# A change to a kernel

A Trainium2 kernel in Tile for eight cores. Each change is traced through the code before it is run; then its result is given, and at the end why.

## The inputs

From the reference program:

~~~python
D_MODEL = 1024
BATCH = 1
SEQ = 1024
DEPTH = 1
HEAD_DIM = 64
ROT_DIM = HEAD_DIM // 4
ROPE_THETA = 500000.0
NSA_HEADS = 8
NSA_KV_GROUPS = 2
NSA_HPG = NSA_HEADS // NSA_KV_GROUPS
CMP_BLOCK = 32
CMP_STRIDE = 16
CMP_HIDDEN = 256
SLC_BLOCK = 64
SLC_TOPK = 16
WINDOW = 512
NSA_QBLOCK = 64
FORCED_SCORE = 1e4
HGRN_HEADS = 4
HGRN_DK = 64
HGRN_DV = 64
HGRN_CHUNK = 64
MEM_HEADS = 4
MEM_TOKENS = 256
NSA_WIDTH = NSA_HEADS * HEAD_DIM
NSA_KV_WIDTH = NSA_KV_GROUPS * HEAD_DIM
HGRN_WIDTH = HGRN_HEADS * HGRN_DK
MEM_WIDTH = MEM_HEADS * HEAD_DIM
MIX_WIDTH = NSA_WIDTH + HGRN_WIDTH + MEM_WIDTH
IN_SIZES = (NSA_WIDTH, NSA_KV_WIDTH, NSA_KV_WIDTH, NSA_KV_WIDTH, NSA_KV_WIDTH, NSA_KV_WIDTH, NSA_KV_WIDTH,
            3 * NSA_HEADS, HGRN_WIDTH, HGRN_WIDTH, HGRN_WIDTH, HGRN_WIDTH, MEM_WIDTH)
IN_WIDTH = sum(IN_SIZES)
D_FF = 2816
EPS = 1e-6
MASK_VALUE = -1e30
kernel_name = "hybrid_nsa_hgrn2_memory_macaron"
~~~

The reference program's inputs, by name, type and shape, before any split over the cores:

~~~text
x: bfloat16 [1, 1024, 1024]
mem: bfloat16 [1, 256, 1024]
ffn1_norm: bfloat16 [1, 1024]
ffn1_w_gate: bfloat16 [1, 1024, 2816]
ffn1_w_up: bfloat16 [1, 1024, 2816]
ffn1_w_down: bfloat16 [1, 2816, 1024]
mix_norm: bfloat16 [1, 1024]
w_in: bfloat16 [1, 1024, 2584]
w_out: bfloat16 [1, 1024, 1024]
nsa_q_norm: bfloat16 [1, 64]
nsa_k_norm: bfloat16 [1, 64]
cmp_pos_k: bfloat16 [1, 32, 64]
cmp_w1_k: bfloat16 [1, 2048, 256]
cmp_w2_k: bfloat16 [1, 256, 64]
cmp_pos_v: bfloat16 [1, 32, 64]
cmp_w1_v: bfloat16 [1, 2048, 256]
cmp_w2_v: bfloat16 [1, 256, 64]
nsa_out_norm: bfloat16 [1, 512]
hgrn_lb_logits: bfloat16 [2, 256]
hgrn_out_norm: bfloat16 [1, 256]
mem_norm: bfloat16 [1, 1024]
mem_w_k: bfloat16 [1, 1024, 256]
mem_w_v: bfloat16 [1, 1024, 256]
mem_q_norm: bfloat16 [1, 64]
mem_k_norm: bfloat16 [1, 64]
mem_out_norm: bfloat16 [1, 256]
ffn2_norm: bfloat16 [1, 1024]
ffn2_w_gate: bfloat16 [1, 1024, 2816]
ffn2_w_up: bfloat16 [1, 1024, 2816]
ffn2_w_down: bfloat16 [1, 2816, 1024]
~~~

## The kernel

This version passes the check below. Parts that the changes do not touch are left out, as marked.

~~~python
from contextlib import ExitStack
import numpy as np
import ml_dtypes
import concourse.bass as bass
from concourse import mybir
F32 = mybir.dt.float32
F16 = mybir.dt.float16
BF16 = mybir.dt.bfloat16
U16 = mybir.dt.uint16
ACT = mybir.ActivationFunctionType
ALU = mybir.AluOpType
AX = mybir.AxisListType
D = 1024
# ... lines 14 to 18 left out
GROUPS = [list(range(8))]
C_K, C_V, PW1 = 0, 256, 516
C_T, C_S, PW2 = 0, 128, 388
# ... lines 22 to 28 left out
def _consts():
# ... lines 30 to 34 left out
    id16 = np.eye(128, dtype=np.float16)
    pos = np.arange(1024, dtype=np.float32)
# ... lines 37 to 58 left out
    for li, L in enumerate([64, 32, 16]):
# ... lines 60 to 71 left out
def _body(tc, nc, ins, outs, es):
    pid = nc.partition_id()
    C = {k: nc.inline_tensor(v, name="c_" + k) for k, v in _consts().items()}
    cp = es.enter_context(tc.sbuf_pool(name="const", bufs=1))
# ... lines 76 to 79 left out
    V, S, G, T = nc.vector, nc.scalar, nc.gpsimd, nc.tensor
    E_ = mybir.EngineType
    es.enter_context(tc.manual_schedule(engines={E_.PE, E_.Activation, E_.DVE, E_.Pool, E_.SP}))
    def bank(shape, dt=F32):
        return pb.tile(shape, dt, name="bank", tag="bank")
# ... lines 85 to 87 left out
    id16 = fix[:, 0:128].bitcast(F16)
    masks = fix[:, 128:768].bitcast(BF16)
    idb, m_own, m_far, m_ownT, m_farT = [masks[:, j * 128:(j + 1) * 128] for j in range(5)]
# ... lines 91 to 93 left out
    hgain = cp.tile([128, 4, 64], BF16, name="hgains")
# ... lines 95 to 100 left out
    ksa = op.tile([97, 2, 9, 128], F16, name="ksa")
    kwa = op.tile([97, 2, 5, 128], F16, name="kwa")
# ... lines 103 to 119 left out
    for j, nm in enumerate(["mix_norm", "ffn2_norm", "mem_norm"]):
        nc.gpsimd.dma_start(out=vecs[8 * j + 8:8 * j + 16, :], in_=ins[nm][0].rearrange("(a b) -> a b", b=128))
    for r0, n, nm in [(32, 4, "nsa_out_norm"), (36, 2, "hgrn_out_norm"), (38, 2, "mem_out_norm")]:
        nc.gpsimd.dma_start(out=vecs[r0:r0 + n, :], in_=ins[nm][0].rearrange("(a b) -> a b", b=128))
    nc.gpsimd.dma_start(out=vecs[40:44, :], in_=ins["hgrn_lb_logits"][:, :].rearrange("l (a b) -> (l a) b", b=128))
    for j, nm in enumerate(["nsa_q_norm", "nsa_k_norm", "mem_q_norm", "mem_k_norm"]):
# ... lines 126 to 130 left out
    ones = cp.tile([128, 128], F32, name="ones")
# ... lines 132 to 136 left out
        S.activation(dst, ss, ACT.Ln, bias=epsb[:dst.shape[0], 0:1], scale=1.0 / n)
        S.activation(dst, dst, ACT.Exp, scale=-0.5)
# ... lines 139 to 143 left out
        V.tensor_tensor_reduce(out=junk[:, :n], in0=src, in1=src, scale=1.0, scalar=0.0, op0=ALU.mult, op1=ALU.add, accum_out=dst)
# ... lines 145 to 164 left out
    FT = [(0, 128), (128, 128), (256, 96)]
    aT1 = ep.tile([128, 3, 8, 128], F16, name="aT1")
    def up_mm(hf, fi):
        sl = slice(4 * hf, 4 * hf + 4)
        f0, fw = FT[fi]
# ... lines 170 to 174 left out
    def up_act(hf, fi, pg, pu):
        sl = slice(4 * hf, 4 * hf + 4)
        f0, fw = FT[fi]
# ... lines 178 to 199 left out
    def chunk():
        return wp.tile([128, 8, 512], BF16, name="wchunk", tag="wchunk")
# ... lines 202 to 217 left out
    w1, w2, pos = {}, {}, {}
    for a in "kv":
# ... lines 220 to 223 left out
        pos[a] = cp.tile([16, 128], BF16, name="pos" + a)
        nc.sync.dma_start(out=pos[a][:], in_=ins["cmp_pos_" + a][0].rearrange("(k l) d -> k (l d)", l=2))
    w_ig = win_tile(1816, 512)
# ... lines 227 to 235 left out
    qA = op.tile([97, 8, 128], F16, name="qA")
# ... lines 237 to 243 left out
    def scaled_T(src, r, mul, gcol, dst, ks, evac=("V", "A")):
        dg = a2.tile([128, 128], F16, name="dg")
        V.tensor_scalar(dg[:], id16, r, mul, ALU.mult, ALU.mult)
        plain_T(src, dg[:], gcol, dst, ks, evac)
    def plain_T(src, dg, gcol, dst, ks, evac=("V", "A")):
        ks = list(ks)
        for i in range(0, len(ks), 4):
            kk = ks[i:i + 4]
            n = len(kk)
            pt = bank([128, 4, 128])
            for j, k in enumerate(kk):
                T.matmul(pt[:, j, :], src[:, k * 128:(k + 1) * 128], dg, start=True, stop=True)
            if evac[(i // 4) % len(evac)] == "V":
                V.tensor_tensor(dst[:, kk[0]:kk[0] + n, :], pt[:, :n, :], gains[:, gcol + kk[0]:gcol + kk[0] + n].unsqueeze(2).to_broadcast([128, n, 128]), ALU.mult)
            else:
                for j, k in enumerate(kk):
                    S.activation(dst[:, k, :], pt[:, j, :], ACT.Copy, scale=gains[:, gcol + k:gcol + k + 1])
    def proj(wt, w, hT):
        ps = bank([128, 512])
        for k in range(8):
            T.matmul(ps[:, :w], hT[:, k, :], wt[:, k, :w], start=k == 0, stop=k == 7)
        return ps
    def rope_to(dst, src, nh):
        t = a2.tile([128, 2, 8, 16], F32, name="ropet")
        bc = lambda a: a.unsqueeze(1).to_broadcast([128, nh, a.shape[1]])
        V.tensor_tensor(t[:, 0, :nh, :], src[:, :, 0:16], bc(rope[:, 0:16]), ALU.mult)
        V.tensor_tensor(t[:, 1, :nh, 0:8], src[:, :, 8:16], bc(rope[:, 16:24]), ALU.mult)
        V.tensor_tensor(t[:, 1, :nh, 8:16], src[:, :, 0:8], bc(rope[:, 24:32]), ALU.mult)
        V.tensor_tensor(dst[:, :, 0:16], t[:, 0, :nh, :], t[:, 1, :nh, :], ALU.add)
    def head_sq(srcs):
        sq = a2.tile([128, 8, 64], F32, name="sq")
        n = 0
        for s_ in srcs:
            m = s_.shape[1]
            S.activation(sq[:, n:n + m, :], s_, ACT.Square)
            n += m
        return sq[:, :n, :]
    def head_fin(sq):
        n = sq.shape[1]
        ss = a2.tile([128, 8], F32, name="hss", bufs=4)
        V.tensor_reduce(ss[:, :n], sq, AX.X, ALU.add)
        rstd_of(ss[:, :n], ss[:, :n], 64)
        return ss[:, :n]
    def hg(j, n):
        return hgain[:, j:j + 1, :].to_broadcast([128, n, 64])
    def bch(r, n):
        return r.unsqueeze(2).to_broadcast([128, n, 64])
    def sigmoid(dst, src):
        S.activation(dst, src, ACT.Relu, bias=c80[:, 0:1])
        S.activation(dst, dst, ACT.Exp, bias=c80[:, 0:1], scale=-1.0)
        S.activation(dst, dst, ACT.Ln, bias=one1[:, 0:1])
        S.activation(dst, dst, ACT.Exp, scale=-1.0)
# ... lines 296 to 304 left out
    def evac(dst, src):
# ... lines 306 to 310 left out
    def down(c0, w):
        pt = piece(part, c0, w)
        m = 512 // w
        for t in range(0, 8, m):
            po = bank([128, m, w])
# ... lines 316 to 320 left out
        with tc.collective(replica_groups=GROUPS, shared_outs=[rc], sems=1) as cc:
            (recv,) = cc.sems
            inc = cc.remote_dma_broadcast_einops(rc, pt, remote_sem=recv, rearrange="R p S f -> S p R f")
            cc.wait_inc(recv, inc, acquire=[rc])
# ... lines 325 to 339 left out
    for t in range(2):
        scaled_T(memx[:, t, :], ssm[:, t:t + 1], 1.0, 24, memh[:, :, t * 128:(t + 1) * 128], range(8))
    down(*PIECES[1])
    down(*PIECES[2])
    def mem_mm(t):
        pk = bank([128, 2, 4, 64])
        for c, wt in enumerate((w_mk, w_mv)):
# ... lines 347 to 349 left out
    def mem_post(t, pk):
        sq = head_sq([pk[:, 0]])
        S.copy(vm[:, t, :, 0:64], pk[:, 1])
        kmf = a2.tile([128, 4, 64], F32, name="kmf")
        V.tensor_tensor(kmf[:], pk[:, 0], hg(3, 4), ALU.mult)
        rm = head_fin(sq)
        kmn = a2.tile([128, 4, 64], F16, name="kmn")
        V.tensor_tensor(kmn[:], kmf[:], bch(rm, 4), ALU.mult)
        return kmn
    def mem_T(t, kmn):
        ptm = bank([64, 4, 128], F16)
        for h in range(4):
            T.transpose(ptm[:, h, :], kmn[:, h, :], id16)
        S.copy(kmT[:, :, t * 128:(t + 1) * 128], ptm[:])
    lbt = op.tile([128, 4], F32, name="lbt")
# ... lines 365 to 370 stand in the diff
    pk1 = mem_mm(1)
    x1_piece(1, *PIECES[1])
    x1_piece(2, *PIECES[2])
    es1.close()
    ap = es.enter_context(tc.sbuf_pool(name="act", bufs=1, reuse_waits="tile"))
    def sum_rstd(ss, n, d):
        r = a2.tile([128, 1], F32, name="r1")
        V.tensor_reduce(r[:], ss[:, 0:n], AX.X, ALU.add)
        rstd_of(r[:], r[:], d)
        return r
    hT = ap.tile([128, 8, 128], F16, name="hT", tag="hT")
    r1 = sum_rstd(ss1, 3, D)
    mem_T(0, kmn0)
    scaled_T(x1s, r1[:, 0:1], 1.0 / ASC, 8, hT, range(8))
    pay1r = ap.tile([128, PW1], U16, name="pay1")
    pay1 = pay1r[:].bitcast(F16)
    ev1r = ap.tile([128, 12, PW1], U16, name="every1")
    every1 = ev1r[:].bitcast(F16)
    vpay = pay1[:, C_V:C_V + 260].rearrange("p (j d) -> p j d", d=65)
    G.memset(vpay[:, :, 64:65], 1.0)
    G.memset(ev1r[:, 0:4, :], 0)
    ps_kv = proj(w_kv, 512, hT)
# ... lines 393 to 395 left out
    sqk = a2.tile([128, 8, 64], F32, name="sq")
    S.activation(sqk[:, 0:2, :], kv3[:, 4:6, :], ACT.Square)
    V.tensor_tensor(kn[:, :, 0, :], kv3[:, 4:6, :], hg(1, 2), ALU.mult)
    ps_kw = proj(w_kw, 280, hT)
    kw3 = ps_kw[:, 0:256].rearrange("p (h d) -> p h d", d=64)
    krc = ap.tile([128, 4, 64], F16, name="krc")
    rope_to(krc[:, 0:2, :], kv3[:, 0:2, :], 2)
    S.activation(sqk[:, 2:4, :], kw3[:, 0:2, :], ACT.Square)
    V.tensor_tensor(kn[:, :, 1, :], kw3[:, 0:2, :], hg(1, 2), ALU.mult)
    psqf = bank([128, 4, 128])
    for j in range(4):
        for k in range(8):
            T.matmul(psqf[:, j, :], w_qf[:, k, j * 128:(j + 1) * 128], hT[:, k, :], start=k == 0, stop=k == 7)
    rk = head_fin(sqk[:, 0:4, :]).rearrange("p (b g) -> p g b", b=2)
    S.copy(vpay[:, 0:2, 0:64], kv3[:, 6:8, :])
    S.copy(vpay[:, 2:4, 0:64], kw3[:, 2:4, :])
    S.copy(krc[:, 0:2, 16:64], kv3[:, 0:2, 16:64])
    S.copy(krc[:, 2:4, :], kv3[:, 2:4, :])
    knf = kn[:].rearrange("p g b d -> p (g b) d")
    rope_to(knf, knf, 4)
    kr = ap.tile([128, 2, 2, 64], F16, name="kr")
    V.tensor_tensor(kr[:], kn[:], rk.unsqueeze(3).to_broadcast([128, 2, 2, 64]), ALU.mult)
# ... lines 418 to 423 stand in the diff
    V.tensor_copy(kpay, ptk[:])
    with tc.collective(replica_groups=GROUPS, shared_outs=[ev1r[:, 4:12, :]], sems=1) as cc:
# ... lines 426 to 478 stand in the diff
    for ai, a in enumerate("kv"):
        for ht in range(2):
            for ab in range(2):
# ... lines 482 to 558 stand in the diff
    ob = ap.tile([128, 8, 64], F32, name="ob")
    mixh = ap.tile([128, D], F16, name="mixh")
    ssy = ap.tile([128, 2], F32, name="ssy")
    ssn = ap.tile([128, 2], F32, name="ssn")
    mT = ap.tile([128, 8, 128], F16, name="mT")
    def bc4(m):
        return m.unsqueeze(1).to_broadcast([128, 4, 128])
    def masked4(mask, lhs, rhs):
        ps = bank([128, 4, 128])
        T.matmul(ps[:], idb, bc4(mask), start=True, stop=True)
# ... lines 569 to 571 left out
    def mx_own(g):
        ps = masked4(m_own, lambda j: qA[:, g * 4 + j, :], lambda j: ksa[:, g, 0, :])
        V.tensor_reduce(mxs[:, g * 4:g * 4 + 4, 0], ps[:], AX.X, ALU.max)
    def mx_sel(g, j, c):
        h = g * 4 + j
        ps = bank([128, 512])
        T.matmul(ps[:], qA[:, h, :], ksa[:, g, 1 + 4 * c:5 + 4 * c, :], start=True, stop=True)
        V.tensor_reduce(mxs[:, h, 1 + c:2 + c], ps[:], AX.X, ALU.max)
    def mx_far(g):
        ps = masked4(m_far, lambda j: qA[:, g * 4 + j, :], lambda j: kwa[:, g, 4, :])
        V.tensor_reduce(mxw[:, g * 4:g * 4 + 4, 0], ps[:], AX.X, ALU.max)
    def mx_win(g, j):
        h = g * 4 + j
        ps = bank([128, 4, 128])
        T.matmul(ps[:], qA[:, h, :], kwa[:, g, 0:4, :], start=True, stop=True)
        T.matmul(ps[:, 0, :], idb, m_own, start=False, stop=True, skip_group_check=True)
        V.tensor_reduce(mxw[:, h, 1:2], ps[:].rearrange("p a b -> p (a b)"), AX.X, ALU.max)
    def mx_fin(g, br):
        qt, mx = ((qS, mxs), (qW, mxw))[br]
        nm = a2.tile([128, 4], F32, name="nm")
# ... lines 592 to 597 stand in the diff
        S.copy(qt[64:68, g * 4:g * 4 + 4, :], pn[64:68])
    def vsl(g, j):
        if j == 0:
            return vpay[:, g, :]
        return every1[:, 3 + j, C_V + g * 65:C_V + g * 65 + 65]
    def vwn(g, j):
        if j == 0:
            return vpay[:, 2 + g, :]
        return vwin[:, j if j < 4 else 0, g, :]
    def p_score(g, br, j):
        qt, kt = ((qS, ksa), (qW, kwa))[br]
        ps = bank([128, 4, 128])
        mask = m_ownT if j == 0 else (m_farT if (br == 1 and j == 4) else None)
        if mask is not None:
            T.matmul(ps[:], idb, bc4(mask), start=True, stop=False)
        T.matmul(ps[:], kt[:, g, j, :], qt[:, g * 4:g * 4 + 4, :], start=mask is None, stop=True)
        P = a2.tile([128, 4, 128], F16, name="P", bufs=4)
        S.activation(P[:], ps[:], ACT.Exp)
        return P
    def p_val(po, g, br, j, P):
        if j == 0:
            T.matmul(po[:].rearrange("p a b -> p (a b)"), id16, zer[:, 0:260], start=True, stop=True, skip_group_check=True)
        vf = (vsl, vwn)[br]
        nt = (9, 5)[br]
        for h in range(4):
            T.matmul(po[:, h, :], P[:, h, :], vf(g, j), start=False, stop=j == nt - 1, skip_group_check=True)
    def p_fin(po, g, br, last):
        ls = a2.tile([128, 4], F32, name="ls")
        V.reciprocal(ls[:], po[:, :, 64])
        V.tensor_tensor(facs[:, 1 + br, g * 4:g * 4 + 4], ls[:], gates[:, g * 4:g * 4 + 4, 1 + br], ALU.mult)
        ot = a2.tile([128, 4, 64], F32, name="ot")
        V.tensor_tensor(ot[:], po[:, :, 0:64], facs[:, 1 + br, g * 4:g * 4 + 4].unsqueeze(2).to_broadcast([128, 4, 64]), ALU.mult)
        if last:
            dst = mixh[:, g * 256:g * 256 + 256]
            V.tensor_tensor(dst.rearrange("p (h d) -> p h d", d=64), ob[:, g * 4:g * 4 + 4, :], ot[:], ALU.add)
# ... lines 633 to 645 stand in the diff
    def mem_q2(qmn):
        ptm = bank([64, 4, 128], F16)
        for h in range(4):
            T.transpose(ptm[:, h, :], qmn[:, h, :], id16)
        qmT = ap.tile([64, 4, 128], F16, name="qmT")
        S.copy(qmT[:], ptm[:])
        return qmT
    nmm = ap.tile([128, 4], F32, name="nmm")
    pm = ap.tile([128, 4, 256], F16, name="pm")
    def mem_s(hp, qmT):
        psm = bank([128, 2, 256])
        for j in range(2):
            T.matmul(psm[:, j, :], qmT[:, hp * 2 + j, :], kmT[:, hp * 2 + j, :], start=True, stop=True)
# ... lines 659 to 670 stand in the diff
                T.matmul(pom[:, h, :], pmT[:, h * 2 + t, :], vm[:, t, h, :], start=t == 0, stop=t == 1)
        return pom
    def mem_fin(pom):
        rl = ap.tile([128, 4], F32, name="rlm")
        V.reciprocal(rl[:], pom[:, :, 64])
        V.tensor_tensor(mixh[:, 768:1024].rearrange("p (a b) -> p a b", b=64), pom[:, :, 0:64], bch(rl[:], 4), ALU.mult)
        sumsq(ssy[:, 1:2], mixh[:, 768:1024], 256)
        rstd_of(ssy[:, 1:2], ssy[:, 1:2], 256)
    AT = ap.tile([128, 4, 128], BF16, name="AT")
    ATv = AT[:].rearrange("s (p h) t -> s p h t", h=2)
    def hg_z():
        E03 = E[:, 0:3, :]
        V.scalar_tensor_tensor(E03, E03, -1.0, E03, ALU.mult, ALU.min)
        S.activation(E[:, 0:5, :], E[:, 0:5, :], ACT.Exp)
        for li, L in enumerate([64, 32, 16]):
            for half, src in ((0, k2), (1, q2)):
                vw = lambda a: a.rearrange("p (n h l) -> p n h l", h=2, l=L)[:, :, half, :]
                G.tensor_tensor(vw(Z[:, li, :]), vw(E[:, li, :]), vw(src), ALU.mult)
        G.tensor_tensor(Z[:, 3, :], E[:, 3, :], q2, ALU.mult)
        G.tensor_tensor(Z[:, 4, :], E[:, 4, :], k2, ALU.mult)
        G.tensor_tensor(Z[:, 5, :], Ex[:, 0, :], q2, ALU.mult)
    def hg_intra(hh):
        r = slice(hh * 64, hh * 64 + 64)
        pA = bank([128, 2, 128])
        T.matmul(pA[:].rearrange("a b c -> a (b c)"), id16, zer[:, 0:256], start=True, stop=True)
        for p in range(2):
            for li, L in enumerate([64, 32, 16]):
                for n in range(64 // L):
                    s0 = 2 * L * n
# ... lines 700 to 711 left out
    smk = ap.tile([128, 7, 128], F32, name="smk", tag="s4", bufs=1)
    def hg_state():
        decm = ap.tile([128, 8, 2], F32, name="decm")
        G.tensor_tensor(decm[:], sev[:, :, 128:130], svt[:, 0:8].unsqueeze(2).to_broadcast([128, 8, 2]), ALU.mult)
        G.tensor_tensor(decm[:], decm[:], svt[:, 8:16].unsqueeze(2).to_broadcast([128, 8, 2]), ALU.add)
        G.memset(wsuf[:, 6, :], 1.0)
        for r in range(5, -1, -1):
            G.tensor_tensor(wsuf[:, r, :], wsuf[:, r + 1, :], decm[:, r + 1, :], ALU.mult)
        G.tensor_tensor(wsuf[:, 0:7, :], wsuf[:, 0:7, :], svt[:, 0:7].unsqueeze(2).to_broadcast([128, 7, 2]), ALU.mult)
        for p in range(2):
            G.tensor_tensor(smk[:, :, p * 64:p * 64 + 64], sev[:, 0:7, p * 64:p * 64 + 64], wsuf[:, 0:7, p:p + 1].to_broadcast([128, 7, 64]), ALU.mult)
    def hg_state2():
        st = ap.tile([128, 128], F32, name="st")
        V.tensor_reduce(st[:], smk[:].rearrange("p r k -> p k r"), AX.X, ALU.add)
        V.tensor_copy(stb[:].rearrange("p a b -> p (a b)"), st[:])
    oh = ap.tile([128, 4, 64], F32, name="oh", tag="s2", bufs=6)
    def hg_out1():
        poh = bank([128, 4, 64])
        for hd in range(4):
            T.matmul(poh[:, hd, :], AT[:, hd, :], vh[:, hd, :], start=True, stop=True)
        ohi = ap.tile([128, 4, 64], F32, name="ohi", tag="s2", bufs=6)
        pois = []
        for hh in range(2):
            poi = bank([128, 2, 64])
            r = slice(hh * 64, hh * 64 + 64)
            for p in range(2):
                T.matmul(poi[:, p, :], Z[r, 5, p * 128:(p + 1) * 128], stb[r, p, :], start=True, stop=True)
            pois.append(poi)
        for hh in range(2):
            S.copy(ohi[:].rearrange("t (p h) v -> t p h v", h=2)[:, :, hh, :], pois[hh][:])
# ... lines 742 to 748 stand in the diff
    hid16 = ap.tile([128, 2, 4, 64], F16, name="hid16")
    sgh = ap.tile([128, 2, 4, 64], F32, name="sgh", tag="s2", bufs=6)
    def cmp_hid():
        eT = ev2[:, :, C_T:C_T + 128].rearrange("p r (h b j n) -> p r h b j n", h=2, b=2, j=4)
        for ht in range(2):
            hv = hid[:, ht].rearrange("p j (r n) -> p j r n", n=8)
            ea = eT[:, :, ht, 0].rearrange("p r j n -> p j r n")
            eb = eT[:, :, ht, 1].rearrange("p r j n -> p j r n")
            G.tensor_tensor(hv[:, :, :, 0:7], ea[:, :, :, 0:7], eb[:, :, :, 1:8], ALU.add)
            G.tensor_tensor(hv[:, :, 0:7, 7], ea[:, :, 0:7, 7], eb[:, :, 1:8, 0], ALU.add)
            G.tensor_copy(hv[:, :, 7, 7], ea[:, :, 7, 7])
    def cmp_sig():
        sigmoid(sgh[:], hid[:])
        V.tensor_tensor(hid16[:], hid[:], sgh[:], ALU.mult)
    vc = ap.tile([64, 2, 64], F16, name="vc")
    kcT = ap.tile([64, 2, 64], F16, name="kcT")
    def cmp_kv():
        pc = bank([64, 4, 64])
        for j in range(4):
            a = "kv"[j // 2]
            for ht in range(2):
                T.matmul(pc[:, j, :], hid16[:, ht, j, :], w2[a][:, ht, :], start=ht == 0, stop=ht == 1)
        sqc = ap.tile([64, 2, 64], F32, name="sqc", tag="s2", bufs=6)
        S.activation(sqc[:], pc[:, 0:2, :], ACT.Square)
# ... lines 773 to 781 stand in the diff
        ptkc = bank([64, 2, 64], F16)
        for g in range(2):
            T.transpose(ptkc[:, g, :], kcn[:, g, :], id16[0:64, 0:64])
        S.copy(kcT[:], ptkc[:])
    pcs = ap.tile([128, 8, 64], F32, name="pcs", tag="s2", bufs=6)
    pc16 = ap.tile([128, 8, 64], F16, name="pc16")
    lc = ap.tile([128, 8], F32, name="lc")
    def cmp_s():
        psc = bank([128, 8, 64])
        T.matmul(psc[:], idb, cmk[:, 0:64].unsqueeze(1).to_broadcast([128, 8, 64]), start=True, stop=True)
        for h in range(8):
            T.matmul(psc[:, h, :], qA[0:64, h, :], kcT[:, h // 4, :], start=False, stop=True, skip_group_check=True)
        mc = ap.tile([128, 8], F32, name="mc")
        V.tensor_reduce(mc[:], psc[:], AX.X, ALU.max)
        V.tensor_tensor(pcs[:], psc[:], bch(mc[:], 8), ALU.subtract)
# ... lines 797 to 889 stand in the diff
        for i, k in enumerate((6, 7, 4, 5)):
            T.matmul(po[c][:], mT[:, k, :], w_o[c][:, k, :], start=i == 0, stop=False)
    scaled_T(mixh, rn[:, 0:1], 1.0, 32, mT, range(4), evac=("V",))
    x2 = ap.tile([128, D], F32, name="x2", tag="s4")
    x2s = ap.tile([128, D], F16, name="x2s", tag="Z")
    ss2 = ap.tile([128, 2], F32, name="ss2")
    for c in range(2):
        cs = slice(c * 512, c * 512 + 512)
        for k in range(4):
            T.matmul(po[c][:], mT[:, k, :], w_o[c][:, k, :], start=False, stop=k == 3)
        V.tensor_tensor(x2[:, cs], po[c][:], x1[:, cs], ALU.add)
        sumsq(ss2[:, c:c + 1], x2[:, cs], 512)
        V.tensor_scalar(x2s[:, cs], x2[:, cs], ASC, None, ALU.mult)
    hT2 = ap.tile([128, 8, 128], F16, name="hT", tag="hT")
    r2 = sum_rstd(ss2, 2, D)
    scaled_T(x2s, r2[:, 0:1], 1.0 / ASC, 16, hT2, range(8))
    aT2 = ap.tile([128, 22, 128], F16, name="aT2", tag="E")
    ft = 0
    for n, tg, tu in up2:
# ... lines 909 to 917 left out
    for pi, (c0, w) in enumerate([(0, 256), (256, 256), (512, 256), (768, 128), (896, 128)]):
        po = bank([128, 512])
# ... lines 920 to 924 left out
        with tc.collective(replica_groups=GROUPS, shared_outs=[ya], sems=1) as cc:
            (recv,) = cc.sems
            inc = cc.remote_dma_broadcast_einops(ya, yb[:], remote_sem=recv, repeat="R p f -> S p R f")
            cc.wait_inc(recv, inc, acquire=[ya])
# ... lines 929 to 931 left out
~~~

## The check

Each version is built for the chip and then run in the instruction-level simulator with its race detector on. The run must end, and the outputs must be finite and agree with the reference within bounds. A version can fail by a data race, a semaphore race, a deadlock, NaN or inf, wrong values, a read of memory that it has not written, or a refusal by the build. The simulator fills memory that was never written with NaN and refuses most reads of bytes that still belong to an earlier tile. Tile gives a tile its slot at its first write; tiles of one tag take their slots in the order in which the code first writes them, while other ready work may be reordered; a deadlock over slots is found when the kernel is built.

## Change 1, to the kernel above

~~~diff
--- before.py
+++ after.py
@@ -365,6 +365,11 @@
     V.tensor_tensor(lbt[:, 0:2], gains[:, 40:42], gains[:, 42:44], ALU.subtract)
     sigmoid(lbt[:, 0:2], lbt[:, 0:2])
     V.tensor_scalar(lbt[:, 2:4], lbt[:, 0:2], -1.0, 1.0, ALU.mult, ALU.add)
+    ppos = bank([128, 2, 16])
+    for ai, a in enumerate("kv"):
+        T.matmul(ppos[:, ai, :], pos[a][:], idb[:16, :16], start=True, stop=True)
+    posT = op.tile([128, 2, 16], F32, name="posT")
+    S.copy(posT[:], ppos[:])
     pk0 = mem_mm(0)
     kmn0 = mem_post(0, pk0)
     x1_piece(0, *PIECES[0])
@@ -418,6 +423,9 @@
     ptk = bank([128, 2, 128], F16)
     for g in range(2):
         T.transpose(ptk[:, g, :], kr[:, g].rearrange("p b d -> p (b d)"), id16)
+    ptc = bank([64, 4, 128], F16)
+    for j in range(4):
+        T.transpose(ptc[:, j, :], krc[:, j, :], id16)
     ps_qa = proj(w_qa, 512, hT)
     qa3 = ps_qa[:].rearrange("p (h d) -> p h d", d=64)
     kpay = pay1[:, C_K:C_K + 256].rearrange("p (g t) -> p g t", g=2)
@@ -426,53 +434,27 @@
         (recv,) = cc.sems
         inc = cc.remote_dma_broadcast_einops(ev1r[:, 4:12, :], pay1r[:], remote_sem=recv, repeat="R p f -> S p R f")
         cc.wait_inc(recv, inc, acquire=[ev1r[:, 4:12, :]])
+    kcab = ap.tile([128, 2, 4, 64], F16, name="kcab")
+    pev = ptc[:].rearrange("p j (n l two) -> p j n l two", l=8, two=2)
+    for ab in range(2):
+        for ai in range(2):
+            for e in range(2):
+                r = slice(64 * e, 64 * e + 64)
+                V.tensor_tensor(kcab[r, ab, 2 * ai:2 * ai + 2, :].rearrange("p j (n l) -> p j n l", l=8),
+                                pev[:, 2 * ai:2 * ai + 2, :, :, e],
+                                posT[r, ai, ab * 8:ab * 8 + 8].unsqueeze(1).unsqueeze(1).to_broadcast([64, 2, 8, 8]), ALU.add)
     V.tensor_copy(ksa[0:64, :, 0, :], kpay[0:64])
     V.tensor_copy(kwa[0:64, :, 0, :], kpay[64:128])
     sgf = ap.tile([128, 4, 128], F32, name="sgf", tag="s2", bufs=6)
     S.activation(sgf[:], psqf[:], ACT.Relu, bias=c80[:, 0:1])
     S.activation(sgf[:], sgf[:], ACT.Exp, bias=c80[:, 0:1], scale=-1.0)
+    sqq = head_sq([qa3])
     S.activation(sgf[:], sgf[:], ACT.Ln, bias=one1[:, 0:1])
-    sqq = head_sq([qa3])
-    S.activation(sgf[:], sgf[:], ACT.Exp, scale=-1.0)
+    gates = ap.tile([128, 8, 3], F32, name="gates")
+    gf = gates[:].rearrange("p h c -> p (h c)")
+    S.copy(gf, ps_kw[:, 256:280])
     qn = ap.tile([128, 8, 64], F32, name="qn", tag="s2", bufs=6)
     V.tensor_tensor(qn[:], qa3, hg(0, 8), ALU.mult)
-    ptc = bank([64, 4, 128], F16)
-    for j in range(4):
-        T.transpose(ptc[:, j, :], krc[:, j, :], id16)
-    ppos = bank([128, 2, 16])
-    for ai, a in enumerate("kv"):
-        T.matmul(ppos[:, ai, :], pos[a][:], idb[:16, :16], start=True, stop=True)
-    rq = head_fin(sqq)
-    rope_to(qn[:], qn[:], 8)
-    ps_ig = proj(w_ig, 512, hT)
-    qr = ap.tile([128, 8, 64], F16, name="qr")
-    V.tensor_tensor(qr[:], qn[:], bch(rq, 8), ALU.mult)
-    posT = ap.tile([128, 2, 16], F16, name="posT")
-    kce = ap.tile([128, 4, 64], F16, name="kce")
-    pev = ptc[:].rearrange("p j (t two) -> p j t two", two=2)
-    S.copy(posT[:], ppos[:])
-    S.copy(kce[0:64], pev[:, :, :, 0])
-    S.copy(kce[64:128], pev[:, :, :, 1])
-    ptq = bank([64, 8, 128], F16)
-    for h in range(8):
-        T.transpose(ptq[:, h, :], qr[:, h, :], id16)
-    kcab = ap.tile([128, 2, 4, 64], F16, name="kcab")
-    for ab in range(2):
-        for ai in range(2):
-            G.tensor_tensor(kcab[:, ab, 2 * ai:2 * ai + 2, :].rearrange("p j (n l) -> p j n l", l=8),
-                            kce[:, 2 * ai:2 * ai + 2, :].rearrange("p j (n l) -> p j n l", l=8),
-                            posT[:, ai, ab * 8:ab * 8 + 8].unsqueeze(1).unsqueeze(1).to_broadcast([128, 2, 8, 8]), ALU.add)
-    fg = ap.tile([128, 2, 128], F32, name="fg")
-    for p in range(2):
-        V.tensor_scalar(fg[:, p, :], sgf[:, 2 + p, :], lbt[:, 2 + p:3 + p], lbt[:, p:p + 1], ALU.mult, ALU.add)
-    lf = ap.tile([128, 2, 128], F32, name="lf")
-    S.activation(lf[:], fg[:], ACT.Ln)
-    S.copy(qA[0:64, 0:4, :], ptq[:, 0:4, :])
-    kh = ap.tile([128, 2, 128], F32, name="kh")
-    V.tensor_scalar(kh[:], fg[:], -1.0, 1.0, ALU.mult, ALU.add)
-    V.tensor_copy(qA[0:64, 4:8, :], ptq[:, 4:8, :])
-    vh = ap.tile([128, 4, 64], F16, name="vh")
-    S.copy(vh[:], ps_ig[:, 0:256].rearrange("p (h d) -> p h d", d=64))
     pay2r = ap.tile([128, PW2], U16, name="pay2")
     pay2 = pay2r[:].bitcast(F16)
     psT = bank([128, 2, 2, 4, 8])
@@ -482,77 +464,15 @@
                 for lp in range(8):
                     T.matmul(psT[:, ht, ab, 2 * ai:2 * ai + 2, :], w1[a][:, ab * 8 + lp, ht * 128:(ht + 1) * 128],
                              kcab[:, ab, 2 * ai:2 * ai + 2, lp::8], start=lp == 0, stop=lp == 7)
-    E = ap.tile([128, 7, 256], F32, name="E", tag="E")
-    for p in range(2):
-        V.tensor_tensor_scan(E[:, 5, p * 128:(p + 1) * 128], ones[:], lf[:, p, :], 0.0, ALU.mult, ALU.add)
-    b = E[:, 5, :]
-    bv = b.rearrange("p (n l) -> p n l", l=128)
-    V.tensor_tensor(E[:, 6, :].rearrange("p (n l) -> p n l", l=128), bv[:, :, 127:128].to_broadcast([128, 2, 128]), bv, ALU.subtract)
-    Ex = ap.tile([128, 2, 256], F32, name="Ex", tag="s2", bufs=6)
-    S.activation(Ex[:], E[:, 5:7, :], ACT.Exp)
-    qh = ap.tile([128, 2, 128], F32, name="qh")
-    V.scalar_tensor_tensor(qh[:], sgf[:, 0:2, :], 0.125, psqf[:, 0:2, :], ALU.mult, ALU.mult)
-    Z = ap.tile([128, 7, 256], BF16, name="Z", tag="Z")
-    q2 = qh[:].rearrange("p a t -> p (a t)")
-    k2 = kh[:].rearrange("p a t -> p (a t)")
-    for li, L in enumerate([64, 32, 16]):
-        bv = b.rearrange("p (n l) -> p n l", l=2 * L)
-        G.tensor_tensor(E[:, li, :].rearrange("p (n l) -> p n l", l=2 * L), bv,
-                        bv[:, :, L - 1:L].to_broadcast([128, 128 // L, 2 * L]), ALU.subtract)
-    bv = b.rearrange("p (n l) -> p n l", l=16)
-    V.tensor_tensor(Z[:, 6, :], Ex[:, 1, :], k2, ALU.mult)
-    V.tensor_tensor(E[:, 3, :].rearrange("p (n l) -> p n l", l=16), bv, bv[:, :, 7:8].to_broadcast([128, 16, 16]), ALU.subtract)
-    V.tensor_scalar(E[:, 4, :], E[:, 3, :], -1.0, None, ALU.mult)
-    pke = bank([128, 2, 128], BF16)
-    for p in range(2):
-        T.transpose(pke[:, p, :], Z[:, 6, p * 128:(p + 1) * 128], idb)
-    keT = ap.tile([128, 2, 128], BF16, name="keT")
-    S.copy(keT[:], pke[:])
-    S.copy(pay2[:, C_T:C_T + 128], psT[:].rearrange("p a b c d -> p (a b c d)"))
-    pst = bank([128, 2, 64])
-    for hd in range(4):
-        p, hh = hd // 2, hd % 2
-        T.matmul(pst[hh * 64:hh * 64 + 64, p, :], keT[:, p, hh * 64:hh * 64 + 64], vh[:, hd, :], start=True, stop=True)
-    stp = pay2[:, C_S:C_S + 260].bitcast(F32)
-    S.copy(stp[:, 128:130], Ex[:, 0, :].rearrange("p (a t) -> p a t", a=2)[:, :, 127])
-    S.copy(stp[:, 0:128], pst[:].rearrange("p a b -> p (a b)"))
-    ev2r = ap.tile([128, 8, PW2], U16, name="every2")
-    ev2 = ev2r[:].bitcast(F16)
-    with tc.collective(replica_groups=GROUPS, shared_outs=[ev2r[:]], sems=1) as cc:
-        (recv,) = cc.sems
-        inc = cc.remote_dma_broadcast_einops(ev2r[:], pay2r[:], remote_sem=recv, repeat="R p f -> S p R f")
-        cc.wait_inc(recv, inc, acquire=[ev2r[:]])
-    gh = ap.tile([128, 256], F32, name="gh")
-    gates = ap.tile([128, 8, 3], F32, name="gates")
-    gf = gates[:].rearrange("p h c -> p (h c)")
-    S.copy(gh[:], ps_ig[:, 256:512])
-    sgg = ap.tile([128, 256], F32, name="sgg", tag="s2", bufs=6)
-    gate = cp.tile([1, 8], U16, name="gate")
-    nc.sync.dma_start(out=gate[:], in_=ev2r[0:1, 7, 0:8])
-    w_o = []
-    for c in range(2):
-        t = chunk()
-        nc.sync.dma_start(out=t[:], in_=ins["w_out"][0][:, c * 512:(c + 1) * 512].rearrange("(k p) f -> p k f", p=128))
-        w_o.append(t)
-    up2 = []
-    f0 = 0
-    for n in (4, 4, 4, 4, 4, 2):
-        w = n * 128
-        pair = []
-        for nm in ("gate", "up"):
-            t = chunk()
-            nc.sync.dma_start(out=t[:, :, :w], in_=ins["ffn2_w_" + nm][0][:, f0:f0 + w].rearrange("(k p) f -> p k f", p=128))
-            pair.append(t)
-        up2.append((n, pair[0], pair[1]))
-        f0 += w
-    dn2 = []
-    for c in range(2):
-        dn2.append([])
-        for f in (0, 8, 16):
-            n = min(8, 22 - f)
-            t = chunk()
-            nc.sync.dma_start(out=t[:, :n, :], in_=ins["ffn2_w_down"][0][f * 128:(f + n) * 128, c * 512:(c + 1) * 512].rearrange("(k p) d -> p k d", p=128))
-            dn2[c].append(t)
+    rq = head_fin(sqq)
+    S.activation(sgf[:], sgf[:], ACT.Exp, scale=-1.0)
+    rope_to(qn[:], qn[:], 8)
+    qr = ap.tile([128, 8, 64], F16, name="qr")
+    V.tensor_tensor(qr[:], qn[:], bch(rq, 8), ALU.mult)
+    ptq = bank([64, 8, 128], F16)
+    for h in range(8):
+        T.transpose(ptq[:, h, :], qr[:, h, :], id16)
+    ps_ig = proj(w_ig, 512, hT)
     mxs = ap.tile([128, 8, 3], F32, name="mxs")
     mxw = ap.tile([128, 8, 2], F32, name="mxw")
     facs = ap.tile([128, 3, 8], F32, name="facs")
@@ -592,6 +512,9 @@
         V.tensor_reduce(nm[:], mx[:, g * 4:g * 4 + 4, :], AX.X, ALU.max, negate=True)
         nmz = a2.tile([128, 4, 4], F16, name="nmz")
         V.tensor_tensor(nmz[:], nm[:].unsqueeze(2).to_broadcast([128, 4, 4]), d16, ALU.mult)
+        return qt, nmz
+    def mx_fin2(g, f):
+        qt, nmz = f
         pn = bank([128, 4, 128])
         for h in range(4):
             T.matmul(pn[64:68, h, :], nmz[:, h, :], id16, start=True, stop=True)
@@ -633,13 +556,111 @@
             sumsq(ssn[:, g:g + 1], dst, 256)
         else:
             V.tensor_tensor(ob[:, g * 4:g * 4 + 4, :], ob[:, g * 4:g * 4 + 4, :], ot[:], ALU.add)
+    evk = every1[:, 4:12, C_K:C_K + 256].rearrange("p r (g t) -> p g r t", g=2)
+    wsl = every1[:, bass.ds(pid, 4), :]
+    wk = wsl[64:128, :, C_K:C_K + 256].rearrange("p r (g t) -> p g r t", g=2)
+    vwin = ap.tile([128, 4, 2, 65], F16, name="vwin")
+    def gather_w(g):
+        G.tensor_copy(kwa[0:64, g, 1:4, :], wk[:, g, 1:4, :])
+        G.tensor_copy(kwa[0:64, g, 4, :], wk[:, g, 0, :])
+    fg = ap.tile([128, 2, 128], F32, name="fg")
+    for p in range(2):
+        V.tensor_scalar(fg[:, p, :], sgf[:, 2 + p, :], lbt[:, 2 + p:3 + p], lbt[:, p:p + 1], ALU.mult, ALU.add)
+    lf = ap.tile([128, 2, 128], F32, name="lf")
+    S.activation(lf[:], fg[:], ACT.Ln)
+    S.copy(qA[0:64, 0:4, :], ptq[:, 0:4, :])
+    kh = ap.tile([128, 2, 128], F32, name="kh")
+    V.tensor_scalar(kh[:], fg[:], -1.0, 1.0, ALU.mult, ALU.add)
+    V.tensor_copy(qA[0:64, 4:8, :], ptq[:, 4:8, :])
+    gather_w(0)
+    E = ap.tile([128, 7, 256], F32, name="E", tag="E")
+    for p in range(2):
+        V.tensor_tensor_scan(E[:, 5, p * 128:(p + 1) * 128], ones[:], lf[:, p, :], 0.0, ALU.mult, ALU.add)
+    b = E[:, 5, :]
+    bv = b.rearrange("p (n l) -> p n l", l=128)
+    V.tensor_tensor(E[:, 6, :].rearrange("p (n l) -> p n l", l=128), bv[:, :, 127:128].to_broadcast([128, 2, 128]), bv, ALU.subtract)
+    Ex = ap.tile([128, 2, 256], F32, name="Ex", tag="s2", bufs=6)
+    S.activation(Ex[:], E[:, 5:7, :], ACT.Exp)
+    vh = ap.tile([128, 4, 64], F16, name="vh")
+    S.copy(vh[:], ps_ig[:, 0:256].rearrange("p (h d) -> p h d", d=64))
+    V.tensor_copy(ksa[0:64, 0, 1:9, :], evk[0:64, 0])
+    mx_own(0)
+    Z = ap.tile([128, 7, 256], BF16, name="Z", tag="Z")
+    qh = ap.tile([128, 2, 128], F32, name="qh")
+    q2 = qh[:].rearrange("p a t -> p (a t)")
+    k2 = kh[:].rearrange("p a t -> p (a t)")
+    for li, L in enumerate([64, 32, 16]):
+        bv = b.rearrange("p (n l) -> p n l", l=2 * L)
+        G.tensor_tensor(E[:, li, :].rearrange("p (n l) -> p n l", l=2 * L), bv,
+                        bv[:, :, L - 1:L].to_broadcast([128, 128 // L, 2 * L]), ALU.subtract)
+    V.tensor_tensor(Z[:, 6, :], Ex[:, 1, :], k2, ALU.mult)
+    mx_sel(0, 0, 0)
+    pke = bank([128, 2, 128], BF16)
+    for p in range(2):
+        T.transpose(pke[:, p, :], Z[:, 6, p * 128:(p + 1) * 128], idb)
+    keT = ap.tile([128, 2, 128], BF16, name="keT")
+    S.copy(keT[:], pke[:])
+    S.copy(pay2[:, C_T:C_T + 128], psT[:].rearrange("p a b c d -> p (a b c d)"))
+    bv = b.rearrange("p (n l) -> p n l", l=16)
+    V.scalar_tensor_tensor(qh[:], sgf[:, 0:2, :], 0.125, psqf[:, 0:2, :], ALU.mult, ALU.mult)
+    V.tensor_tensor(E[:, 3, :].rearrange("p (n l) -> p n l", l=16), bv, bv[:, :, 7:8].to_broadcast([128, 16, 16]), ALU.subtract)
+    V.tensor_scalar(E[:, 4, :], E[:, 3, :], -1.0, None, ALU.mult)
+    mx_sel(0, 0, 1)
+    mx_sel(0, 1, 0)
+    pst = bank([128, 2, 64])
+    for hd in range(4):
+        p, hh = hd // 2, hd % 2
+        T.matmul(pst[hh * 64:hh * 64 + 64, p, :], keT[:, p, hh * 64:hh * 64 + 64], vh[:, hd, :], start=True, stop=True)
+    stp = pay2[:, C_S:C_S + 260].bitcast(F32)
+    S.copy(stp[:, 128:130], Ex[:, 0, :].rearrange("p (a t) -> p a t", a=2)[:, :, 127])
+    S.copy(stp[:, 0:128], pst[:].rearrange("p a b -> p (a b)"))
+    ev2r = ap.tile([128, 8, PW2], U16, name="every2")
+    ev2 = ev2r[:].bitcast(F16)
+    with tc.collective(replica_groups=GROUPS, shared_outs=[ev2r[:]], sems=1) as cc:
+        (recv,) = cc.sems
+        inc = cc.remote_dma_broadcast_einops(ev2r[:], pay2r[:], remote_sem=recv, repeat="R p f -> S p R f")
+        cc.wait_inc(recv, inc, acquire=[ev2r[:]])
+    gh = ap.tile([128, 256], F32, name="gh")
+    S.copy(gh[:], ps_ig[:, 256:512])
+    sgg = ap.tile([128, 256], F32, name="sgg", tag="s2", bufs=6)
+    gate = cp.tile([1, 8], U16, name="gate")
+    nc.sync.dma_start(out=gate[:], in_=ev2r[0:1, 7, 0:8])
+    w_o = []
+    for c in range(2):
+        t = chunk()
+        nc.sync.dma_start(out=t[:], in_=ins["w_out"][0][:, c * 512:(c + 1) * 512].rearrange("(k p) f -> p k f", p=128))
+        w_o.append(t)
+    up2 = []
+    f0 = 0
+    for n in (4, 4, 4, 4, 4, 2):
+        w = n * 128
+        pair = []
+        for nm in ("gate", "up"):
+            t = chunk()
+            nc.sync.dma_start(out=t[:, :, :w], in_=ins["ffn2_w_" + nm][0][:, f0:f0 + w].rearrange("(k p) f -> p k f", p=128))
+            pair.append(t)
+        up2.append((n, pair[0], pair[1]))
+        f0 += w
+    dn2 = []
+    for c in range(2):
+        dn2.append([])
+        for f in (0, 8, 16):
+            n = min(8, 22 - f)
+            t = chunk()
+            nc.sync.dma_start(out=t[:, :n, :], in_=ins["ffn2_w_down"][0][f * 128:(f + n) * 128, c * 512:(c + 1) * 512].rearrange("(k p) d -> p k d", p=128))
+            dn2[c].append(t)
     def mem_q1():
         ps_qm = proj(w_qm, 256, hT)
         qm3 = ps_qm[:, 0:256].rearrange("p (h d) -> p h d", d=64)
         sq = head_sq([qm3])
         qmf = a2.tile([128, 4, 64], F32, name="kmf")
         V.tensor_tensor(qmf[:], qm3, hg(2, 4), ALU.mult)
-        rm = head_fin(sq)
+        return sq, qmf
+    def mem_q1b(f):
+        sq, qmf = f
+        return head_fin(sq), qmf
+    def mem_q1c(f):
+        rm, qmf = f
         qmn = ap.tile([128, 4, 64], F16, name="qmn")
         V.tensor_tensor(qmn[:], qmf[:], bch(rm, 4), ALU.mult)
         return qmn
@@ -659,12 +680,14 @@
         V.tensor_reduce(nmm[:, hp * 2:hp * 2 + 2], psm[:], AX.X, ALU.max, negate=True)
         for j in range(2):
             S.activation(pm[:, hp * 2 + j, :], psm[:, j, :], ACT.Exp, bias=nmm[:, hp * 2 + j:hp * 2 + j + 1])
-    def mem_pv():
+    def mem_pT():
         pmT = ap.tile([128, 8, 128], F16, name="pmT", tag="pmT")
         ptp = bank([128, 8, 128], F16)
         for j in range(8):
             T.transpose(ptp[:, j, :], pm[:, j // 2, (j % 2) * 128:(j % 2) * 128 + 128], id16)
         S.copy(pmT[:], ptp[:])
+        return pmT
+    def mem_pv(pmT):
         pom = bank([128, 4, 65])
         for h in range(4):
             for t in range(2):
@@ -742,7 +765,8 @@
         V.tensor_tensor(oh[:], poh[:], ohi[:], ALU.add)
         return head_sq([oh[:]])
     def hg_out2(sq):
-        rh = head_fin(sq)
+        return head_fin(sq)
+    def hg_out3(rh):
         V.tensor_tensor(oh[:], oh[:], bch(rh, 4), ALU.mult)
         V.tensor_tensor(mixh[:, 512:768], oh[:].rearrange("p a b -> p (a b)"), gh[:], ALU.mult)
     hid = ap.tile([128, 2, 4, 64], F32, name="hid", tag="s2", bufs=6)
@@ -773,9 +797,12 @@
         S.copy(vc[:], pc[:, 2:4, :])
         ssc = ap.tile([64, 2], F32, name="ssc")
         V.tensor_reduce(ssc[:], sqc[:], AX.X, ALU.add)
+        V.tensor_tensor(sqc[:], pc[:, 0:2, :], hgain[0:64, 1:2, :].to_broadcast([64, 2, 64]), ALU.mult)
         rstd_of(ssc[:], ssc[:], 64)
+        return sqc, ssc
+    def cmp_kv2(f):
+        sqc, ssc = f
         kcn = ap.tile([64, 2, 64], F16, name="kcn")
-        V.tensor_tensor(sqc[:], pc[:, 0:2, :], hgain[0:64, 1:2, :].to_broadcast([64, 2, 64]), ALU.mult)
         V.tensor_tensor(kcn[:], sqc[:], ssc[:].unsqueeze(2).to_broadcast([64, 2, 64]), ALU.mult)
         return kcn
     def cmp_kT(kcn):
@@ -797,93 +824,148 @@
         S.activation(pcs[:], pcs[:], ACT.Exp)
     def cmp_p():
         V.tensor_tensor(pc16[:], pcs[:], cmk[:, 64:128].unsqueeze(1).to_broadcast([128, 8, 64]), ALU.mult)
+        V.tensor_reduce(lc[:], pc16[:], AX.X, ALU.add)
+        V.tensor_scalar(lc[:], lc[:], 1e-30, None, ALU.max)
+        V.reciprocal(lc[:], lc[:])
+        V.tensor_tensor(facs[:, 0, :], lc[:], gates[:, :, 0], ALU.mult)
+    def cmp_pT():
         ptpc = bank([64, 8, 128], F16)
         for h in range(8):
             T.transpose(ptpc[:, h, :], pc16[:, h, :], id16)
-        V.tensor_reduce(lc[:], pc16[:], AX.X, ALU.add)
         pcT = ap.tile([64, 8, 128], F16, name="pcT", tag="pmT")
         V.tensor_copy(pcT[:], ptpc[:])
-        V.tensor_scalar(lc[:], lc[:], 1e-30, None, ALU.max)
-        V.reciprocal(lc[:], lc[:])
-        V.tensor_tensor(facs[:, 0, :], lc[:], gates[:, :, 0], ALU.mult)
+        return pcT
+    def cmp_o(pcT):
         poc = bank([128, 8, 64])
         for h in range(8):
             T.matmul(poc[:, h, :], pcT[:, h, :], vc[:, h // 4, :], start=True, stop=True)
         V.tensor_tensor(ob[:], poc[:], bch(facs[:, 0, :], 8), ALU.mult)
-    evk = every1[:, 4:12, C_K:C_K + 256].rearrange("p r (g t) -> p g r t", g=2)
-    wsl = every1[:, bass.ds(pid, 4), :]
-    wk = wsl[64:128, :, C_K:C_K + 256].rearrange("p r (g t) -> p g r t", g=2)
-    vwin = ap.tile([128, 4, 2, 65], F16, name="vwin")
-    def gather_w(g):
-        G.tensor_copy(kwa[0:64, g, 1:4, :], wk[:, g, 1:4, :])
-        G.tensor_copy(kwa[0:64, g, 4, :], wk[:, g, 0, :])
-    mx_own(0)
-    V.tensor_copy(ksa[0:64, 0, 1:9, :], evk[0:64, 0])
-    gather_w(0)
-    mx_sel(0, 0, 0)
+    box = {}
+    def B(k, f, *a):
+        box[k] = f(*[box[x] for x in a])
+    units = [(0, 0, j) for j in range(9)] + [(0, 1, j) for j in range(5)] + [(1, 0, j) for j in range(9)] + [(1, 1, j) for j in range(5)]
+    todo, queue = list(units), []
+    def pv_pop():
+        g, br, j, P = queue.pop(0)
+        if j == 0:
+            box["po"] = bank([128, 4, 65])
+        p_val(box["po"], g, br, j, P)
+        if j == (9, 5)[br] - 1:
+            fins.append((box["po"], g, br))
+    fins = []
+    def P_():
+        if todo:
+            g, br, j = todo.pop(0)
+            queue.append((g, br, j, p_score(g, br, j)))
+        if len(queue) > 2 or not todo:
+            pv_pop()
+    def F_():
+        po, g, br = fins.pop(0)
+        p_fin(po, g, br, br == 1)
     hg_z()
-    mx_sel(0, 0, 1)
-    qmn = mem_q1()
+    sigmoid(gf, gf)
+    sigmoid(sgg[:], gh[:])
+    mx_sel(0, 1, 1)
+    B("q1", mem_q1)
+    mx_sel(0, 2, 0)
+    B("q2", mem_q1b, "q1")
+    mx_sel(0, 2, 1)
     mem_T(1, kmn1)
-    mx_sel(0, 1, 0)
-    mx_sel(0, 1, 1)
-    qmT = mem_q2(qmn)
-    sigmoid(gf, ps_kw[:, 256:280])
-    mx_sel(0, 2, 0)
-    mx_sel(0, 2, 1)
-    mem_s(0, qmT)
     mx_sel(0, 3, 0)
+    B("q3", mem_q1c, "q2")
     mx_sel(0, 3, 1)
-    mx_fin(0, 0)
-    mem_s(1, qmT)
+    B("f00", lambda: mx_fin(0, 0))
     V.tensor_copy(qS[0:64], qA[0:64])
     mx_far(0)
+    B("qmT", mem_q2, "q3")
     mx_win(0, 0)
-    pom = mem_pv()
+    mx_fin2(0, box["f00"])
     mx_win(0, 1)
+    mem_s(0, box["qmT"])
+    P_()
     mx_win(0, 2)
+    mem_s(1, box["qmT"])
     cmp_hid()
+    G.tensor_tensor(gh[:], gh[:], sgg[:], ALU.mult)
     gather_w(1)
     G.tensor_copy(vwin[:].rearrange("p r g d -> p r (g d)"), wsl[:, :, C_V + 130:C_V + 260])
     hg_state()
+    P_()
     mx_win(0, 3)
-    mx_fin(0, 1)
     V.tensor_copy(qW[0:64], qA[0:64])
+    B("f01", lambda: mx_fin(0, 1))
+    P_()
     V.tensor_copy(ksa[0:64, 1, 1:9, :], evk[0:64, 1])
-    units = [(0, 0, j) for j in range(9)] + [(0, 1, j) for j in range(5)] + [(1, 0, j) for j in range(9)] + [(1, 1, j) for j in range(5)]
-    state = {"q": [], "po": None}
-    def pv_pop():
-        g, br, j, P = state["q"].pop(0)
-        if j == 0:
-            state["po"] = bank([128, 4, 65])
-        p_val(state["po"], g, br, j, P)
-        if j == (9, 5)[br] - 1:
-            p_fin(state["po"], g, br, br == 1)
-    box = {}
-    def gate_h():
-        sigmoid(sgg[:], gh[:])
-        G.tensor_tensor(gh[:], gh[:], sgg[:], ALU.mult)
-    seq = [lambda: mx_own(1), lambda: mx_sel(1, 0, 0), lambda: mx_sel(1, 0, 1), lambda: cmp_sig(), lambda: mx_sel(1, 1, 0),
-           lambda: mx_sel(1, 1, 1), lambda: mx_sel(1, 2, 0),
-           lambda: box.update(kcn=cmp_kv()), lambda: mx_sel(1, 2, 1), lambda: mx_sel(1, 3, 0),
-           lambda: cmp_kT(box["kcn"]), lambda: mx_sel(1, 3, 1), lambda: mx_fin(1, 0), lambda: cmp_s(),
-           lambda: mx_far(1), lambda: mx_win(1, 0), lambda: cmp_p(), lambda: mx_win(1, 1), lambda: mx_win(1, 2), lambda: mx_win(1, 3),
-           lambda: mx_fin(1, 1), lambda: mem_fin(pom), lambda: hg_intra(0), lambda: hg_intra(1), lambda: hg_state2(),
-           lambda: gate_h(),
-           lambda: box.update(sq=hg_out1()), lambda: hg_out2(box["sq"]),
-           lambda: scaled_T(mixh, ssy[:, 1:2], 1.0, 32, mT, (6, 7)), lambda: plain_T(mixh, id16, 32, mT, (4, 5), evac=("V",))]
-    per = [2, 2, 2, 2, 2, 2, 2, 2, 1, 1, 1, 1, 1, 1] + [1] * 14
-    for i, (g, br, j) in enumerate(units):
-        P = p_score(g, br, j)
-        state["q"].append((g, br, j, P))
-        for _ in range(per[i]):
-            if seq:
-                seq.pop(0)()
-        if len(state["q"]) > 1:
-            pv_pop()
-    while seq:
-        seq.pop(0)()
-    pv_pop()
+    mx_own(1)
+    B("pmT", mem_pT)
+    P_()
+    mx_sel(1, 0, 0)
+    mx_fin2(0, box["f01"])
+    P_()
+    mx_sel(1, 0, 1)
+    B("pom", mem_pv, "pmT")
+    cmp_sig()
+    P_()
+    mx_sel(1, 1, 0)
+    P_()
+    mx_sel(1, 1, 1)
+    B("c1", cmp_kv)
+    P_()
+    mx_sel(1, 2, 0)
+    mem_fin(box["pom"])
+    P_()
+    mx_sel(1, 2, 1)
+    B("c2", cmp_kv2, "c1")
+    P_()
+    mx_sel(1, 3, 0)
+    cmp_kT(box["c2"])
+    P_()
+    mx_sel(1, 3, 1)
+    B("f10", lambda: mx_fin(1, 0))
+    P_()
+    mx_far(1)
+    cmp_s()
+    P_()
+    mx_win(1, 0)
+    mx_fin2(1, box["f10"])
+    P_()
+    mx_win(1, 1)
+    P_()
+    cmp_p()
+    mx_win(1, 2)
+    P_()
+    mx_win(1, 3)
+    B("f11", lambda: mx_fin(1, 1))
+    B("pcT", cmp_pT)
+    P_()
+    hg_intra(0)
+    P_()
+    cmp_o(box["pcT"])
+    F_()
+    P_()
+    mx_fin2(1, box["f11"])
+    P_()
+    F_()
+    hg_intra(1)
+    P_()
+    hg_state2()
+    P_()
+    scaled_T(mixh, ssy[:, 1:2], 1.0, 32, mT, (6, 7))
+    P_()
+    B("h1", hg_out1)
+    P_()
+    P_()
+    B("h2", hg_out2, "h1")
+    P_()
+    P_()
+    hg_out3(box["h2"])
+    P_()
+    P_()
+    plain_T(mixh, id16, 32, mT, (4, 5), evac=("V",))
+    while todo or queue:
+        P_()
+        if fins:
+            F_()
     rn = sum_rstd(ssn, 2, 512)
     po = [bank([128, 512]) for _ in range(2)]
     for c in range(2):
~~~

### Trace

1. Hunks, in order.
 - 365: `ppos` and `posT` move up; `posT` becomes F32 in pool `op`.
 - 418: `ptc` transposes move ahead of `ps_qa`.
 - 426: `kce` goes; `kcab` is now a VectorE add of PSUM `ptc` and `posT`. `gates` is filled by `S.copy(gf, ps_kw...)`. The scan, `E`, `Z`, state and second collective leave this place.
 - 482: that block and the weight loads go; `rq`, `qr`, `ptq`, `ps_ig` follow `psT`.
 - 592: `mx_fin` splits, with `pn` in `mx_fin2`.
 - 633: the removed block returns, mixed with `gather_w(0)`, `mx_own(0)` and three `mx_sel`; `mem_q1` splits in three.
 - 659, 742, 773, 797: `mem_pv`, `hg_out2`, `cmp_kv`, `cmp_p` split.
 - 797 to the end: the `seq`/`per` driver becomes explicit calls of `P_`, `F_` and `B`, with lists `todo`, `queue`, `fins`.

2. `posT`. `T.matmul(ppos[:, ai, :], pos[a][:], idb[:16, :16], ...)` gives [128,16] for each of two values. `pos[a]` is loaded by the sync DMA near line 221, above the new place. `S.copy(posT[:], ppos[:])` writes all 128x32 values before `kcab`. `op` also serves `lbt` a few lines above, so it is open. Growth is 128 bytes per partition. Closed.

3. `kcab`. Is the add legal with `ptc` on partitions 0..63 and `posT[r]` on 64..127 when e=1? Only one input is in PSUM, which the Trainium skill's PSUM page allows for VectorE. The other is the only SBUF tensor, so the quadrant rule for two SBUF inputs does not apply. F16 PSUM reads at offset e=1 are 2-byte aligned. Shapes: `pev[:, 2*ai:2*ai+2, :, :, e]` is [64,2,8,8], as are the output and the broadcast. The loops cover both `ab`, both `ai` and both halves, so all of `kcab` is written before `psT` reads it. The token of parity e lands in partitions 64e.., as `kce` did. Closed.

4. PSUM banks, in code order. `ps_kv` ends at the `krc[:, 2:4, :]` copy. At `ps_qa` the live ones are `ps_kw`, `psqf`, `ptk`, `ptc`, `ps_qa`: five. `ps_kw` ends at the `gf` copy. At `ps_ig`: `psqf`, `psT`, `ptq`, `ps_ig`, four. At `mx_own(0)` `ptq` has been read by both `qA` copies, so four again with its own bank. The later held tiles are `pom`, one `po` in use and those waiting in `fins`. PSUM has eight banks; the pool's `bufs` is on a line left out, but these counts stay below eight.

5. Tag `s2`, bufs=6. First writes: `sgf`, `qn`, `Ex`, `sgg`, `hid`, `sgh`, then `sqc`. By `sqc`, `sgf` was last read in `qh`, `qn` in `qr`, `Ex` in `hg_z`, and `sgg` in the `gh` multiply. All of these stand earlier in the code, so `sqc`, `pcs`, `ohi` and `oh` have slots. Tag `pmT`: `mem_pv` reads `pmT` before `cmp_pT` writes `pcT`. Closed.

6. Moved producers. `sigmoid(gf, gf)` follows the copy into `gf` and precedes `cmp_p`. `mx_own(0)` follows both `qA` copies. `mx_sel(0, ...)` follows `V.tensor_copy(ksa[0:64, 0, 1:9, :], evk[0:64, 0])`. `pay2` gets columns 0..127 and 128..387, all 388, before its broadcast. `smk`, `hid` and the other consumers of `ev2` come after the collective. Closed.

7. Does each score find its maxima? Number the `P_` calls; call n scores unit n-1. Call 1 follows `mx_fin2(0, box["f00"])` and the `qS` copy. Units 9..13 are (0,1,j), starting at call 10; `mx_fin2(0, box["f01"])` precedes call 5. Unit 14 is (1,0,0), call 15; `mx_fin2(1, box["f10"])` precedes call 14. Unit 23 is (1,1,0), call 24; `mx_fin2(1, box["f11"])` precedes call 20. Closed.

8. P slots. `if len(queue) > 2 or not todo` pops once three are queued: call 3 pushes unit 2 and pops unit 0. Call n from 3 to 28 pops unit n-3. At most three `P` tiles live, bufs=4. Closed.

9. Does each of the four accumulators reach `p_fin`? `fins.append` fires when the popped j is the last: units 8, 13, 22, 27, thus calls 11, 16, 25 and the one popping unit 27. Explicit `P_` calls, by what stands before them: `mem_s(0)` 1, `hg_state` 2, f01 3, pmT 4, `mx_fin2(0,f01)` 5, `cmp_sig` 6, `mx_sel(1,1,0)` 7, c1 8, `mem_fin` 9, c2 10, `cmp_kT` 11, f10 12, `cmp_s` 13, `mx_fin2(1,f10)` 14, `mx_win(1,1)` 15, `mx_win(1,2)` 16, pcT 17, `hg_intra(0)` 18, first `F_` 19, `mx_fin2(1,f11)` 20, `hg_intra(1)` 21, `hg_state2` 22, `scaled_T` 23, h1 24 and 25, h2 26 and 27, `hg_out3` 28 and 29.

10. The explicit `F_` calls are two: after `cmp_o` (fins holds (0,0) and (0,1), pops (0,0), and `ob` is already written) and after call 20 (pops (0,1)). `fins` is empty until call 25 adds (1,0).

11. The tail. Call 28 pushes unit 27, empties `todo` and pops unit 25, leaving `[26, 27]`. Call 29 pops 26, leaving `[27]`. Then `while todo or queue:` runs once: `P_()` pops 27 and appends (1,1), so `fins` is [(1,0), (1,1)]. `F_()` pops (1,0). Now `todo` and `queue` are both empty and the loop ends. (1,1) stays in `fins`; its `p_fin` with `last=True` is never traced. One iteration drains one of the two entries.

12. Consequence. `p_fin` with g=1, last, is the printed writer of `mixh[:, 256:512]` and, through `sumsq(ssn[:, g:g + 1], ...)`, of `ssn[:, 1]`. `rn = sum_rstd(ssn, 2, 512)` reads `ss[:, 0:2]`, so column 1 is read unwritten. `scaled_T(mixh, rn[:, 0:1], 1.0, 32, mT, range(4), ...)` then reads `mixh` blocks 2 and 3, also unwritten. The other `mixh` writers are 512:768 (`hg_out3`), 768:1024 (`mem_fin`) and 0:256. `ap` is opened after `es1.close()`, so those bytes either still belong to an earlier tile or hold NaN.

13. Weighing. Steps 2 to 8 close. The undrained `fins` is settled while the kernel is traced and holds on every schedule. The first effect is the read of `ssn[:, 1]`, before any output. The forecast is a read of unwritten memory.

Verdict before the run: it reads memory that it has not written, or goes out of bounds (chance of passing: 4 in 100).

### Result

The version read memory that it had not written, or went out of bounds.

~~~text
concourse.bass_interp.WorkerFailure: Worker process crashed during simulation: 1 (exit code 1), 2 (exit code 1), 3 (exit code 1), 4 (exit code 1), 5 (exit code 1), 6 (exit code 1), 7 (exit code 1), 8 (exit code 1)
Worker 1 raised RuntimeError: Attempt to read data for sbuf tensor ssn_1019 (id: 111) accessed memory that's potentially conflicting with
- rcv_493 (line 300, id: 64)
(The other workers' errors are in this exception's `raised`, and on stderr.)
~~~

## Trying a fix

Steps 11 and 12 found this fault. The refused read of `ssn_1019` (id 111) is the read of `ssn[:, 1]` in `sum_rstd`; `rcv_493` (id 64, line 300) is the earlier tile on those bytes. The loop's single pass must finish both accumulators left in `fins`.

~~~diff
--- before.py
+++ after.py
@@ -965,5 +965,5 @@
     while todo or queue:
         P_()
-        if fins:
+        while fins:
             F_()
     rn = sum_rstd(ssn, 2, 512)
~~~

The one pass of the outer loop pops unit 27 and then traces `F_` for (1,0) and (1,1), so `mixh[:, 256:512]` and `ssn[:, 1]` are written before `rn`. The order keeps the update of `ob` ahead of its last read. Two accumulator banks are live there, before the two output banks of `po`. No tile is added beyond those of the missing `p_fin`. The remaining risk is a race or wrong value in the moved code that the early stop hid. Chance of passing: 88 in 100.

The patched version passed the check.

The run confirms that draining `fins` completely in the closing pass is enough for the check; the patched version was not run on a chip. The patch cures the fault. It adds no wait, tile or engine order beyond the missing `p_fin` itself, and gives up no part of the change. Another place to mend is an explicit `F_()` after call 25, where (1,0) enters `fins`, which leaves one entry for the old `if`.

## Why change 1 failed

What decides the case is the stated rule of the check: most reads of bytes that still belong to an earlier tile are refused, this one among them. A tile takes its slot at its first write, and no write had ever covered column 1 of `ssn`. Before the change `pv_pop` called `p_fin` itself, so popping the last block also finished its group. A chip would be harmed: by the code, group 1's combined output never reaches `mixh` (not run).

The trace in hindsight. The forecast was right, and by the real cause: steps 9 to 12 counted 29 explicit `P_` calls, one closing pass and two entries in `fins`, and the recount and the passing run agree. A statement in step 1 is false: under 426 it says "The scan, `E`, `Z`, state and second collective leave this place". That hunk takes out `kce`, and moves `fg`, `lf`, `kh`, `vh` and the `qA` copies; the scan to the second collective go in the next hunk. Nothing later rests on it. Step 4 rests partly on the left-out `bufs` of the bank pool. Step 12 left open whether the bytes belong to an earlier tile or hold NaN; the message settles it for `ssn`.

To carry over. When a change defers finishing work from a queue into a second list, count that list's entries against its drain calls to the end, and check that the closing code empties that list too.
